# Finer-grained overlap at two phase boundaries of a hybrid GLA/pool block kernel: input projection to output projection, and FFN products to down projection

A Trainium2 kernel in raw Bass, reviewed for correctness before it was run.

## The reference

~~~python
import jax, jax.numpy as jnp
from jax import lax
import numpy as np
D_MODEL = 2048
BATCH = 1
SEQ = 128
DEPTH = 1
DEC_BATCH = 1
DEC_SEQ = 512
PAST_LEN = 128
GRID_W = 64
MIX_WIDTH = D_MODEL
GLA_WIDTH = MIX_WIDTH // 2
POOL_WIDTH = MIX_WIDTH - GLA_WIDTH
GLA_HEADS = 4
GLA_DV = GLA_WIDTH // GLA_HEADS
GLA_DK = GLA_DV // 2
GLA_KEY_WIDTH = GLA_HEADS * GLA_DK
GLA_GATE_RANK = 16
GLA_GATE_TEMP = 16.0
GLA_CHUNK = 64
POOL_WINDOWS = (2, 4, 8, 16)
POOL_GROUPS = len(POOL_WINDOWS)
POOL_GROUP_DIM = POOL_WIDTH // POOL_GROUPS
D_FF = ((8 * D_MODEL + 2) // 3 + 255) // 256 * 256
ALPHA = (2 * DEPTH) ** 0.25
BETA = (8 * DEPTH) ** -0.25
LN_EPS = 1e-5
Q_OFF = 0
K_OFF = Q_OFF + GLA_KEY_WIDTH
V_OFF = K_OFF + GLA_KEY_WIDTH
G_OFF = V_OFF + GLA_WIDTH
AF_OFF = G_OFF + GLA_WIDTH
AB_OFF = AF_OFF + GLA_GATE_RANK
P_OFF = AB_OFF + GLA_GATE_RANK
IN_WIDTH = P_OFF + POOL_WIDTH
kernel_name = 'hymba_gla_pool_dit_step'
def layer_norm(x, g, b):
    xf = x.astype(jnp.float32)
    mu = jnp.mean(xf, axis=-1, keepdims=True)
    var = jnp.mean(jnp.square(xf - mu), axis=-1, keepdims=True)
    y = (xf - mu) * lax.rsqrt(var + LN_EPS) * g.astype(jnp.float32) + b.astype(jnp.float32)
    return y.astype(x.dtype)
def gla_chunked(q, k, v, log_a, s0):
    B, H, L, dk = q.shape
    dv = v.shape[-1]
    n = L // GLA_CHUNK
    r = lambda t: t.reshape(B, H, n, GLA_CHUNK, t.shape[-1])
    q, k, v, log_a = r(q), r(k), r(v), r(log_a)
    b = jnp.cumsum(log_a, axis=3)
    b_last = b[..., -1:, :]
    qe = q * jnp.exp(b)
    ke = k * jnp.exp(-b)
    kd = k * jnp.exp(b_last - b)
    order = jnp.tril(jnp.ones((GLA_CHUNK, GLA_CHUNK), dtype=bool))
    A = jnp.where(order, jnp.einsum('bhncd,bhnsd->bhncs', qe, ke), 0.0)
    o_intra = jnp.einsum('bhncs,bhnsv->bhncv', A, v)
    U = jnp.einsum('bhncd,bhncv->bhndv', kd, v)
    decay = jnp.exp(b_last[..., 0, :])
    def step(S, inp):
        d, u = inp
        return d[..., None] * S + u, S
    s_final, s_before = lax.scan(step, s0, (jnp.moveaxis(decay, 2, 0), jnp.moveaxis(U, 2, 0)))
    s_before = jnp.moveaxis(s_before, 0, 2)
    o = o_intra + jnp.einsum('bhncd,bhndv->bhncv', qe, s_before)
    return o.reshape(B, H, L, dv), s_final
def _window_bounds(n, w):
    idx = jnp.arange(n)
    lo = jnp.clip(idx - w // 2, 0, n)
    hi = jnp.clip(idx - w // 2 + w, 0, n)
    return lo, hi
def pool_1d(p, w):
    L = p.shape[1]
    P = jnp.concatenate([jnp.zeros_like(p[:, :1]), jnp.cumsum(p, axis=1)], axis=1)
    lo, hi = _window_bounds(L, w)
    cnt = (hi - lo).astype(p.dtype)
    return (P[:, hi] - P[:, lo]) / cnt[None, :, None] - p
def pool_2d(p, w):
    B, L, C = p.shape
    rows = L // GRID_W
    g = p.reshape(B, rows, GRID_W, C)
    P = jnp.pad(jnp.cumsum(jnp.cumsum(g, axis=1), axis=2), ((0, 0), (1, 0), (1, 0), (0, 0)))
    lr, hr = _window_bounds(rows, w)
    lc, hc = _window_bounds(GRID_W, w)
    Ph = P[:, hr]
    Pl = P[:, lr]
    s = Ph[:, :, hc] - Pl[:, :, hc] - Ph[:, :, lc] + Pl[:, :, lc]
    cnt = ((hr - lr)[:, None] * (hc - lc)[None, :]).astype(p.dtype)
    return (s / cnt[None, :, :, None] - g).reshape(B, L, C)
def mixer(h, s0_f, s0_b, on_grid, w_in, w_a2, b_a, gla_norm_g, w_pool, pool_scale, w_out):
    B, L, _ = h.shape
    f32 = jnp.float32
    z = h @ w_in
    q, k, v, g, a_f, a_b, p = jnp.split(z, [K_OFF, V_OFF, G_OFF, AF_OFF, AB_OFF, P_OFF], axis=-1)
    heads = lambda t, d: t.astype(f32).reshape(B, L, GLA_HEADS, d).transpose(0, 2, 1, 3)
    q = heads(q, GLA_DK) * (GLA_DK ** -0.5)
    k = heads(k, GLA_DK)
    v = heads(v, GLA_DV)
    log_a_f = heads(jax.nn.log_sigmoid((a_f @ w_a2[0] + b_a[0]).astype(f32)) / GLA_GATE_TEMP, GLA_DK)
    log_a_b = heads(jax.nn.log_sigmoid((a_b @ w_a2[1] + b_a[1]).astype(f32)) / GLA_GATE_TEMP, GLA_DK)
    flip = lambda t: jnp.flip(t, axis=2)
    o_f, s_f = gla_chunked(q, k, v, log_a_f, s0_f.astype(f32))
    o_b, s_b = gla_chunked(flip(q), flip(k), flip(v), flip(log_a_b), s0_b.astype(f32))
    o = (o_f + flip(o_b)).transpose(0, 2, 1, 3)
    o = o * lax.rsqrt(jnp.mean(jnp.square(o), axis=-1, keepdims=True) + LN_EPS)
    o = o * gla_norm_g.astype(f32).reshape(GLA_HEADS, GLA_DV)
    o = o.reshape(B, L, GLA_WIDTH) * jax.nn.silu(g.astype(f32))
    pf = p.astype(f32)
    pool_fn = pool_2d if on_grid else pool_1d
    pooled = jnp.stack([pool_fn(pf[..., i * POOL_GROUP_DIM:(i + 1) * POOL_GROUP_DIM], w)
                        for i, w in enumerate(POOL_WINDOWS)], axis=2)
    y_pool = jnp.einsum('blgc,gcd->blgd', pooled, w_pool).reshape(B, L, POOL_WIDTH)
    y_pool = y_pool * pool_scale.astype(f32)
    mixed = jnp.concatenate([o, y_pool], axis=-1).astype(h.dtype)
    return mixed @ w_out, s_f, s_b
def block(x, mod, s0_f, s0_b, on_grid, w_in, w_a2, b_a, gla_norm_g, w_pool, pool_scale, w_out,
          ln1_g, ln1_b, w_gu, w_down, ln2_g, ln2_b):
    sh1, sc1, g1, sh2, sc2, g2 = jnp.split(mod, 6, axis=-1)
    h = x * (1 + sc1) + sh1
    m, s_f, s_b = mixer(h, s0_f, s0_b, on_grid, w_in, w_a2, b_a, gla_norm_g, w_pool, pool_scale, w_out)
    x = layer_norm(ALPHA * x + g1 * m, ln1_g, ln1_b)
    h = x * (1 + sc2) + sh2
    gate, up = jnp.split(h @ w_gu, 2, axis=-1)
    f = (jax.nn.silu(gate) * up) @ w_down
    x = layer_norm(ALPHA * x + g2 * f, ln2_g, ln2_b)
    return x, s_f, s_b
def setup_inputs(seed: int = 0) -> dict:
    key = jax.random.key(seed)
    ks = jax.random.split(key, 22)
    nrm = lambda k, shape, s: jax.random.normal(k, shape, jnp.float32) * s
    return {
        'x_prompt': nrm(ks[0], (BATCH, SEQ, D_MODEL), 1.0),
        'x_sample': nrm(ks[1], (DEC_BATCH, DEC_SEQ, D_MODEL), 1.0),
        'state_gla': nrm(ks[2], (DEPTH, 2, DEC_BATCH, GLA_HEADS, GLA_DK, GLA_DV), 0.5),
        'c': nrm(ks[3], (DEC_BATCH, D_MODEL), 1.0),
        'c_ctx': nrm(ks[4], (D_MODEL,), 1.0),
        'ln_in_g': 1.0 + nrm(ks[5], (D_MODEL,), 0.05),
        'ln_in_b': nrm(ks[6], (D_MODEL,), 0.02),
        'w_ada': nrm(ks[7], (DEPTH, D_MODEL, 6 * D_MODEL), 0.5 * D_MODEL ** -0.5),
        'b_ada': nrm(ks[8], (DEPTH, 6 * D_MODEL), 0.02),
        'w_in': nrm(ks[9], (DEPTH, D_MODEL, IN_WIDTH), D_MODEL ** -0.5),
        'w_a2': nrm(ks[10], (DEPTH, 2, GLA_GATE_RANK, GLA_KEY_WIDTH), GLA_GATE_RANK ** -0.5),
        'b_a': nrm(ks[11], (DEPTH, 2, GLA_KEY_WIDTH), 0.5),
        'gla_norm_g': 1.0 + nrm(ks[12], (DEPTH, GLA_WIDTH), 0.05),
        'w_pool': nrm(ks[13], (DEPTH, POOL_GROUPS, POOL_GROUP_DIM, POOL_GROUP_DIM), POOL_GROUP_DIM ** -0.5),
        'pool_scale': 1.0 + nrm(ks[14], (DEPTH, POOL_WIDTH), 0.1),
        'w_out': nrm(ks[15], (DEPTH, MIX_WIDTH, D_MODEL), BETA * MIX_WIDTH ** -0.5),
        'ln1_g': 1.0 + nrm(ks[16], (DEPTH, D_MODEL), 0.05),
        'ln1_b': nrm(ks[17], (DEPTH, D_MODEL), 0.02),
        'w_gu': nrm(ks[18], (DEPTH, D_MODEL, 2 * D_FF), D_MODEL ** -0.5),
        'w_down': nrm(ks[19], (DEPTH, D_FF, D_MODEL), BETA * D_FF ** -0.5),
        'ln2_g': 1.0 + nrm(ks[20], (DEPTH, D_MODEL), 0.05),
        'ln2_b': nrm(ks[21], (DEPTH, D_MODEL), 0.02),
    }
def reference(x_prompt, x_sample, state_gla, c, c_ctx, ln_in_g, ln_in_b, w_ada, b_ada, w_in, w_a2,
              b_a, gla_norm_g, w_pool, pool_scale, w_out, ln1_g, ln1_b, w_gu, w_down, ln2_g, ln2_b):
    xp = layer_norm(x_prompt, ln_in_g, ln_in_b)
    xs = layer_norm(x_sample, ln_in_g, ln_in_b)
    zero_state = jnp.zeros((x_prompt.shape[0], GLA_HEADS, GLA_DK, GLA_DV), jnp.float32)
    states = []
    for l in range(DEPTH):
        lw = (w_in[l], w_a2[l], b_a[l], gla_norm_g[l], w_pool[l], pool_scale[l], w_out[l],
              ln1_g[l], ln1_b[l], w_gu[l], w_down[l], ln2_g[l], ln2_b[l])
        mod_ctx = jax.nn.silu(c_ctx) @ w_ada[l] + b_ada[l]
        mod_lat = (jax.nn.silu(c) @ w_ada[l] + b_ada[l])[:, None, :]
        xp, s_f, s_b = block(xp, mod_ctx, zero_state, zero_state, False, *lw)
        states.append(jnp.stack([s_f, s_b], axis=0))
        xs, _, _ = block(xs, mod_lat, state_gla[l, 0], state_gla[l, 1], True, *lw)
    y_prompt = xp
    y_sample = xs
    new_state_gla = jnp.stack(states, axis=0).astype(x_prompt.dtype)
    return (y_prompt, y_sample, new_state_gla)
_drawn_inputs = setup_inputs
def setup_inputs(seed=0):
    import zlib
    import numpy as np
    out = dict(_drawn_inputs(seed))
    spreads = {}
    factors = {'state_gla': 8.0,
     'gla_norm_g': 21.546,
     'pool_scale': 5.799,
     'ln1_b': 2.814,
     'ln2_b': 2.772}
    for name, (base, spread) in spreads.items():
        noise = np.random.default_rng([zlib.crc32(name.encode()), seed]).standard_normal(out[name].shape)
        drawn = base * np.exp(spread * noise) if base else spread * noise
        out[name] = __import__('jax').numpy.asarray(drawn.astype(out[name].dtype))
    for name, factor in factors.items():
        out[name] = (out[name] * factor).astype(out[name].dtype)
    return out
~~~

## The kernel before

This version passed the check below.

Parts that the change does not touch are left out, as marked.

~~~python
import numpy as np
import concourse.bass as bass
from concourse import mybir
F32 = mybir.dt.float32
F32R = mybir.dt.float32r
U32 = mybir.dt.uint32
ALU = mybir.AluOpType
ACT = mybir.ActivationFunctionType
P = 128
D = 2048
KT = D // P
N_PROMPT, N_SAMPLE = 128, 512
T = N_PROMPT + N_SAMPLE
TT = T // P
HALF = T // 2
GRID_W = 64
ROWS = N_SAMPLE // GRID_W
HEADS, DK, DV = 4, 128, 256
KEYW = HEADS * DK
RANK = 16
GATE_TEMP = 16.0
CHUNK = 64
NCH = T // CHUNK
P_CH = N_PROMPT // CHUNK
WINDOWS = (2, 4, 8, 16)
GROUPW = 256
D_FF = 5632
FB = D_FF // P
ALPHA = 2.0 ** 0.25
EPS = 1e-5
UNIT = 2048
N_IN = 33
N_OUT = 16
SC, SH = 0, 1
V_OFF, G_OFF, A_OFF, P_OFF = 1024, 2048, 3072, 3104
K_ARR = 2 * RANK + 1
# ... lines 37 to 49 left out
PLAN = unit_plan()
assert len(PLAN) == N_IN
KG_ORDER = (2, 3, 0, 1)
C_IDENT, C_TRI, C_ONES, C_IND = 0, 128, 384, 512
C_EPS = 516
C_VEC = 517
V_NORM, V_PSC, V_LNIN, V_LN1, V_BADA, V_COND = 0, 8, 16, 48, 80, 144
N_VEC = 176
C_MOD = C_VEC + N_VEC
C_FOLD = C_MOD + 64
C_STAT = C_FOLD + 64
C_MV = C_STAT + 48
C_BL = C_MV + 40
C_DEC = C_BL + NCH
C_SUM = C_DEC + NCH
C_COND = C_SUM + 2
N_PERM = C_COND + 32 * KT
L_Q, L_K, L_V, L_LA, L_E, L_E3 = 0, 640, 1280, 2560, 3200, 3840
L_QE, L_KE, L_ST, L_O, L_AT, L_WA = 4480, 5120, 5760, 8320, 9600, 10240
L_PA, L_PB, L_PC, L_POOLED, L_RC, L_WP, L_STAGE = 10496, 11280, 11920, 12560, 13840, 14480, 14992
PAD = 8
PROW = GRID_W + 2 * PAD
PPR = N_PROMPT + 2 * PAD
S_XT, S_X = 0, 10240
W_U, W_MIX = 0, 10240
W_GATE = (12800, 10240)
X_FIRST, S_TMP = 10240, 15360
D_RAW = 10240
DG = 4
N_DG = FB // DG
HK = KT // 2
VER = HK * HALF
QUAD = HK * P
B11, B21, B22, T2, T3, T4, T1 = range(7)
X_SLOT = {B21: 0, B22: 2, T2: 1, T3: 3}
SLOT_AFTER = (B21, T2, B22, T3)
N_PROD = 7 * FB
A11, A12, A21, A22, S1 = range(5)
W_OF = (A11, A12, A12, A11, A21, A22, S1)
TURN_A, TURN_B = (0, 6, 7, 5), (2, 3, 4)
LOW = 16384
PRO_ROW, PRO_TMP = 0, 1024
H_RING, H_ROW = 0, 2048
F_A, F_B, F_SIL, F_HF = 0, 640, 960, 1280
G_GATE, G_BIAS, G_LN = 0, 1024, 1536
HIGH = 2560
STEP = 2048
SECTIONS = ((1, SC), (0, SH))
FIRST_STEPS = 32
RING = 3
ADA = [(2, "row", 0), (4, "col", SC), (3, "col", SH), (5, "row", 1)]
X_AFTER = {0: 1, 1: 2, 3: 3, 5: 4}
TURN_AFTER = {0: 0, 1: 1, 3: 2, 4: 3, 6: 4}
N_ADA = 16
ADA_STEPS = 4 * N_ADA
ADA_FROM, ADA_TO = 8, 88
# ... lines 106 to 160 left out
FILLS = []
SCHEDULE = add_pairs(make_schedule(), FILLS)
USES = {(kind, a, b): uses for kind, a, b, uses in SCHEDULE}
# ... lines 164 to 171 left out
STAGE = stage_uses()
STAGE_AT = {key: i for i, key in enumerate(STAGE)}
def spills_before(i, slot):
    return sum(1 for k in range(i) if k % 2 == slot and STAGE[k][0] != "v")
def chunk_order(d):
# ... lines 177 to 185 left out
FINAL = 9
def backbone(nc, x_all, state_gla, w_ada, w_in_b, wa2, w_pool_l, w_out, w_gu_b, w_down, consts,
             vecs, rcnt, rows, y_all, new_state):
    xn_d = nc.dram_tensor("normed_scratch", (TT, P, D), F32, kind="Internal").ap()
    hid_d = nc.dram_tensor("hidden_scratch", (FB, P, T), F32, kind="Internal").ap()
    mix_d = nc.dram_tensor("mixed_scratch", (KT, P, T), F32, kind="Internal").ap()
    gs_d = nc.dram_tensor("silu_g_scratch", (8, P, T), F32, kind="Internal").ap()
    mod_d = nc.dram_tensor("gates_scratch", (2, 2, D), F32, kind="Internal").ap()
# ... lines 194 to 198 left out
    perm = nc.alloc_sbuf_tensor("perm", [P, N_PERM], F32)
    with nc.sbuf_tensor("x_raw", [P, 2 * KT * T], F32) as x_raw:
        pass
    first_ring = x_raw[:, KT * T:2 * KT * T]
    x_hi = nc.alloc_sbuf_tensor("x_hi", [P, KT, T], F32R)
    x_lo = nc.alloc_sbuf_tensor("x_lo", [P, KT, T], F32R)
    raw_w = nc.alloc_sbuf_tensor("raw_w", [P, 2, UNIT], F32)
    w_hi = nc.alloc_sbuf_tensor("w_hi", [P, 2, UNIT], F32R)
    w_lo = nc.alloc_sbuf_tensor("w_lo", [P, 2, UNIT], F32R)
    with nc.sbuf_tensor("low", [P, LOW], F32) as low:
        pass
    low_r = nc.alloc_sbuf_tensor("low_r", [P, LOW], F32R)
    high = nc.alloc_sbuf_tensor("high", [P, HIGH], F32)
    ps = nc.alloc_psum_tensor("ps", [P, 8, 512], F32)
    flat_ps = ps[:, :, :].rearrange("p b c -> p (b c)")
    def sem(name):
        return nc.alloc_semaphore(name)
# ... lines 216 to 247 left out
    FIRST_USES = [[i for i in range(FIRST_STEPS) if first_slot_of(i) == n] for n in range(7)]
# ... lines 249 to 254 left out
    raw_flat = raw_w[:, :, :].rearrange("p s c -> p (s c)")
    def version(v, part, k):
        if v == B11:
            at = X_FIRST + VER * part + HALF * k
# ... lines 259 to 262 left out
        return u_half[:, part, HK * (v - T4) + k]
    def whole(v, part):
        if v == B11:
            return low_r[:, X_FIRST + VER * part:X_FIRST + VER * part + VER]
        if v in X_SLOT:
            return x_flat[part][:, VER * X_SLOT[v]:VER * X_SLOT[v] + VER]
        return u_half[:, part, HK * (v - T4):HK * (v - T4) + HK]
    def raw_version(v, part=1):
        if v in X_SLOT:
            at = KT * T * part + VER * X_SLOT[v]
# ... lines 273 to 276 left out
    h11, h12, h21, h22 = high[:, 0:VER], raw_version(T2, 0), raw_version(T3, 0), raw_version(B22)
    def weight(part, n):
        s = (n + 2) % 4
        return w_slots[part][:, QUAD * s:QUAD * s + QUAD]
# ... lines 281 to 328 left out
    final_state = sem("final_state")
    state_out = sem("state_out")
    squared = sem("squared")
    rms_done = sem("rms_done")
    o_normed = sem("o_normed")
    o_out = sem("o_out")
    staged = sem("staged")
    spilled = [sem("spilled0"), sem("spilled1")]
    pads_zero = sem("pads_zero")
    pa_ready = sem("pa_ready")
    pooled = sem("pooled")
    pool_in = sem("pool_in")
    ada_in = [sem(f"ada_in{i}") for i in range(RING)]
    ada_used = sem("ada_used")
    ada_row = sem("ada_row")
    row_out = sem("row_out")
    mix_in = [sem("mix_in0"), sem("mix_in1")]
    mix_split = sem("mix_split")
    u_in = sem("u_in")
    res_gain = sem("res_gain")
    gate_in = [sem("gate_in0"), sem("gate_in1")]
    out_filled = sem("out_filled")
    out_evac = sem("out_evac")
    ln1_moments = sem("ln1_moments")
    ln1_rstd = sem("ln1_rstd")
    scaled = sem("scaled")
    ln1_scale = sem("ln1_scale")
    ln1_normed = sem("ln1_normed")
    xn_out = sem("xn_out")
    turned2 = sem("turned2")
    h11_ready = sem("h11_ready")
# ... lines 360 to 398 left out
    OUT_ACC = TT * 4
    FU = N_IN + N_OUT
# ... lines 401 to 407 left out
    def _(sp):
        sp.dma_start(perm[:, 0:C_VEC], consts).then_inc(consts_in, 16)
        sp.dma_start(vec(0, N_VEC), vecs).then_inc(consts_in, 16)
        def load_x(t):
            if t >= 3:
                sp.wait_ge(turned, 4 * (t - 2))
            sp.dma_start(lo(S_X + (t % 3) * D, D), x_t[t]).then_inc(x_in[t % 3], 16)
        def load_first(i):
            n = first_slot_of(i)
# ... lines 417 to 421 left out
            group, part = SECTIONS[i // 4 % 2][0], i // 8
            sp.dma_start(first_slot(n), w_ada_v[group, part, i % 4]).then_inc(first_in[n], 16)
        def load_unit(u, src):
            if u >= 2:
# ... lines 426 to 440 left out
        load_unit(2, w_in_b[2])
        sp.wait_ge(h_split, KT)
        for i in range(RING):
            load_ada(i)
        for kind, a, b, uses in SCHEDULE:
# ... lines 446 to 454 left out
            elif kind == "row_store":
                x, k = USES["adasum", a, 0][0]
                sp.wait_ge(drained[x], k + 1)
                sp.dma_start(mod_d[ADA[a // 4][2], :, (a % 4) * 512:(a % 4) * 512 + 512],
                             high[0:2, H_ROW:H_ROW + 512]).then_inc(row_out, 16)
            elif kind == "wa":
                if a:
# ... lines 462 to 470 left out
            elif kind == "final":
                sp.wait_ge(final_state, g + 1)
                sp.dma_start(new_state[b, a], lo(L_ST + FINAL * 256, 256)).then_inc(state_out, 16)
            elif kind == "o_store":
                sp.wait_ge(o_normed, 2 * a + 2)
                sp.dma_start(mix_d[2 * a:2 * a + 2].rearrange("j p c -> p j c"),
                             lo(L_O, 2 * T).rearrange("p (j c) -> p j c", j=2)).then_inc(o_out, 16)
            elif kind == "main" and b == 3 and PLAN[a][0] == "p" and PLAN[a][2] == 0:
                g = PLAN[a][1]
                if g:
                    for x, k in USES["poolmm", g - 1, 0]:
                        sp.wait_ge(filled[x], k + 1)
                else:
                    sp.wait_ge(ada_used, ADA_STEPS)
                sp.dma_start(lo(L_RC, T), rcnt[g:g + 1, :].to_broadcast([P, T])).then_inc(pool_in, 16)
                sp.dma_start(lo(L_WP, 512).rearrange("p (c d) -> p c d", c=2),
                             w_pool_l[g]).then_inc(pool_in, 16)
        def load_mix(i):
            kt = KG_ORDER[i // 4] * 4 + i % 4
            base = W_MIX + (i % 2) * 2 * T
            if i >= 2:
                sp.wait_ge(mix_split, i - 1)
            sp.dma_start(lo(base, T), mix_d[kt]).then_inc(mix_in[i % 2], 16)
            if kt < 8:
                sp.dma_start(lo(base + T, T), gs_d[kt]).then_inc(mix_in[i % 2], 16)
        def load_gates(nb):
            base = W_GATE[nb % 2]
            if nb >= 2:
                sp.wait_ge(out_evac, TT * (nb - 1))
            c = slice(nb * 512, nb * 512 + 512)
            for i in range(2):
                sp.dma_start(lo(base + 512 * i, 512),
                             mod_d[0, i:i + 1, c].to_broadcast([P, 512])).then_inc(gate_in[nb % 2], 16)
            for i, row in enumerate((6, 0, 1)):
                sp.dma_start(lo(base + 1024 + 512 * i, 512),
                             rows[row:row + 1, c].to_broadcast([P, 512])).then_inc(gate_in[nb % 2], 16)
        n_out = spills_before(len(STAGE), 0), spills_before(len(STAGE), 1)
        sp.wait_ge(pooled, 8)
        for x, k in USES["poolmm", 3, 0]:
            sp.wait_ge(filled[x], k + 1)
        for x in range(2):
            sp.wait_ge(spilled[x], 16 * n_out[x])
        sp.wait_ge(o_out, 16 * HEADS)
        sp.wait_ge(row_out, 16 * 8)
        sp.wait_ge(state_out, 16 * 2 * HEADS)
        load_mix(0)
        load_mix(1)
        for x in range(2):
            sp.wait_ge(drained[x], FILLS[x])
        sp.dma_start(u_acc, x_all.rearrange("(t p) c -> p t c", p=P)).then_inc(u_in, 16)
        load_gates(0)
        for i in range(2, N_OUT):
            for m in range(4 * i - 6, min(4 * i - 2, KT)):
                load_mix(m)
            load_unit(N_IN + i, w_out_v[i // 4, KG_ORDER[i % 4]])
            if i == 5:
                sp.wait_ge(mix_split, KT)
            if i in (5, 7, 11):
                load_gates((i + 1) // 4 if i > 5 else 1)
        def load_quad(b, q):
            unit, half = 2 * b + q // 2, q % 2
            if b:
                sp.wait_ge(prod_split, 7 * (b - 1) + (4, 3, 5, 6)[q])
            else:
                sp.wait_ge(split_done, FU - 1 if q >= A21 else FU)
            sp.dma_start(quad(q), w_gu_b[unit, :, QUAD * half:QUAD * half + QUAD]).then_inc(quad_in[q], 16)
        for q in (A21, A22, A11, A12):
            load_quad(0, q)
        for t in range(TT):
            sp.wait_ge(ln1_normed, t + 1)
            sp.dma_start(xn_d[t], u_acc[:, t, :]).then_inc(xn_out, 16)
        def load_hid(j):
            if j < 2:
                sp.wait_ge(prod_done, N_PROD - 7 + B11 + 1)
            else:
                sp.wait_ge(hid_split, j - 1)
            if j < N_DG:
                for x in range(2):
                    sp.wait_ge(hid_out[x], 16 * (j + 1) * DG // 2)
            sp.dma_start(hid_raw(j), hid_d[DG * (j % N_DG):DG * (j % N_DG) + DG].rearrange(
                "k p c -> p k c")).then_inc(hid_in[j % 2], 16)
        def load_down(j):
            if j < 2:
                sp.wait_ge(prod_split, N_PROD - 7 + (4 if j == 0 else 6))
            else:
                sp.wait_ge(split_done, FU + j - 1)
            sp.dma_start(raw_w[:, j % 2, :], w_down_v[j // N_DG, j % N_DG]).then_inc(down_in[j % 2], 16)
        def store_hid(b):
            sp.wait_ge(gated, 2 * b + 2)
            sp.dma_start(hid_d[b], high[:, F_HF + T * (b % 2):F_HF + T * (b % 2) + T]).then_inc(hid_out[b % 2], 16)
        def load_down_rows(nb):
            if nb == 0:
                for x in range(2):
                    sp.wait_ge(hid_out[x], 16 * FB // 2)
            else:
                sp.wait_ge(down_evac, TT * nb)
            c = slice(nb * 512, nb * 512 + 512)
            for i in range(2):
                sp.dma_start(high[:, G_GATE + 512 * i:G_GATE + 512 * i + 512],
                             mod_d[1, i:i + 1, c].to_broadcast([P, 512])).then_inc(down_gates_in, 16)
            sp.dma_start(high[:, G_BIAS:G_BIAS + 512],
                         rows[7:8, c].to_broadcast([P, 512])).then_inc(down_gates_in, 16)
            for i in range(2):
                sp.dma_start(high[:, G_LN + 512 * i:G_LN + 512 * i + 512],
                             rows[2 + i:3 + i, c].to_broadcast([P, 512])).then_inc(down_gates_in, 16)
        for b in range(1, FB):
            load_quad(b, A12)
            load_quad(b, A11)
            if b >= 2:
                store_hid(b - 2)
            load_quad(b, A21)
            load_quad(b, A22)
        load_down(0)
        load_hid(0)
        load_down(1)
        load_hid(1)
        for b in range(FB - 2, FB):
            store_hid(b)
        load_down_rows(0)
        sp.wait_ge(prod_done, N_PROD)
        sp.wait_ge(xn_out, 16 * TT)
        sp.dma_start(u_acc, xn_d.rearrange("t p c -> p t c")).then_inc(xn_in, 16)
        for j in range(4 * N_DG):
            if j + 2 < 4 * N_DG:
                load_hid(j + 2)
                load_down(j + 2)
            if j % N_DG == 2 and j // N_DG:
                load_down_rows(j // N_DG)
        for i in range(2):
            sp.wait_ge(split_done, FU + 4 * N_DG - 1 + i)
            sp.dma_start(raw_w[:, i, :], rows[4 + i:5 + i, :].to_broadcast([P, D])).then_inc(tail_rows_in, 16)
        for t in range(TT):
            sp.wait_ge(y_done, t + 1)
            sp.dma_start(y_t[t], u_acc[:, t, :]).then_inc(y_out, 16)
        sp.wait_ge(y_out, 16 * TT)
    @block.gpsimd
    def _(pool):
        nc.gpsimd.memset(cols(C_COND, 32 * KT), 0.0).then_inc(cond_zero, 1)
        pool.wait_ge(h_split, KT)
        nc.gpsimd.memset(low[2 * RANK:K_ARR, L_AT:L_AT + T], 1.0).then_inc(ones_row, 1)
        pool.wait_ge(ada_used, ADA_STEPS)
        nc.gpsimd.memset(lo(L_PA, PPR + ROWS * PROW), 0.0).then_inc(pads_zero, 1)
        for b in range(FB):
            pool.wait_ge(quad_in[A21], 16 * (b + 1))
            pool.wait_ge(quad_in[A22], 16 * (b + 1))
            if b:
                pool.wait_ge(prod_split, 7 * b)
            else:
                pool.wait_ge(mix_split, KT)
            nc.gpsimd.tensor_tensor(quad(S1), quad(A21), quad(A22), ALU.add).then_inc(s1_formed, 1)
            pool.wait_ge(quad_in[A11], 16 * (b + 1))
# ... lines 622 to 635 left out
    def _(act):
        steps = [0]
        def link(ins):
            steps[0] += 1
            ins.then_inc(act_step, 1)
            act.wait_ge(act_step, steps[0])
        def split_in(u):
            s = u % 2
            act.wait_ge(raw_in[s], 16 * (u // 2 + 1))
            if u >= 2:
                act.wait_ge(unit_used, u - 1)
            nc.scalar.activation(w_hi[:, s, :], raw_w[:, s, :], ACT.Copy).then_inc(w_hi_done, 1)
        act.wait_ge(consts_in, 32)
# ... lines 649 to 692 left out
        def stage_free(i):
# ... lines 694 to 699 left out
            else:
                act.wait_ge(spilled[i % 2], 16 * spills_before(i - 1, i % 2))
        def evac(n):
            kind, h, j, _ = PLAN[n]
            act.wait_ge(unit_used, n + 1)
            if n == 0:
                act.wait_ge(h_split, KT)
            if kind == "a":
                for half in range(2):
# ... lines 709 to 726 left out
            elif kind == "g":
# ... lines 728 to 732 left out
                act.wait_ge(zin_evac, n + 1)
                act.dma_start(gs_d[2 * h + j], stage_slot(i)).then_inc(spilled[i % 2], 16)
            else:
                act.wait_ge(pads_zero, 1)
# ... lines 737 to 748 left out
        for kind, a, b, uses in SCHEDULE:
# ... lines 750 to 753 left out
            elif kind == "vT":
# ... lines 755 to 759 left out
                nc.scalar.activation(tiles(lo(L_V, TT * DV), DV)[:, :, b * P:(b + 1) * P],
                                     tiles(pair(x)), ACT.Copy).then_inc(drained[x], 1)
            elif kind == "gate":
                x, k = uses[0]
                e = lo(L_E, T)
                act.wait_ge(gate_split, g + 1)
                nc.scalar.activation(e, pair(x), ACT.Abs).then_inc(drained[x], 1)
                act.wait_ge(drained[x], k + 1)
                link(nc.scalar.activation(e, e, ACT.Exp, scale=-1.0))
                nc.scalar.activation(e, e, ACT.Ln, bias=1.0).then_inc(softplus, 1)
            elif kind == "cum":
# ... lines 771 to 776 left out
                nc.scalar.activation(lo(L_E, T), pair(x), ACT.Exp,
                                     scale=-1.0).then_inc(drained[x], 1)
            elif kind == "score":
                x, k = uses[1]
                act.wait_ge(filled[x], k + 1)
                nc.scalar.activation(lo(L_LA, T), pair(x), ACT.Copy).then_inc(drained[x], 1)
            elif kind == "square":
                for x, k in USES["mix", a, 1]:
                    act.wait_ge(drained[x], k + 1)
                nc.scalar.activation(lo(L_E, 2 * T), lo(L_O, 2 * T), ACT.Square).then_inc(squared, 1)
            elif kind == "norm":
                x, k = uses[0]
                act.wait_ge(filled[x], k + 1)
                nc.scalar.activation(lo(L_LA, T), pair(x), ACT.Ln, scale=1.0 / DV,
                                     bias=cols(C_EPS, 1)).then_inc(drained[x], 1)
                act.wait_ge(drained[x], k + 1)
                nc.scalar.activation(lo(L_LA, T), lo(L_LA, T), ACT.Exp, scale=-0.5).then_inc(rms_done, 1)
            elif kind == "poolmm":
                for blk, (x, k) in enumerate(uses):
# ... lines 796 to 798 left out
                    nc.scalar.activation(stage_slot(i), pair(x), ACT.Copy,
                                         scale=vec(V_PSC + 2 * a + blk, 1)).then_inc(drained[x], 1)
                    act.wait_ge(drained[x], k + 1)
                    act.dma_start(mix_d[8 + 2 * a + blk], stage_slot(i)).then_inc(spilled[i % 2], 16)
            elif kind == "adarow":
                act.wait_ge(ada_used, 4 * a + 4)
                rows_out = sum(1 for i in range(a) if ADA[i // 4][1] == "row")
                if a and ADA[(a - 1) // 4][1] == "row":
                    act.wait_ge(row_out, 16 * rows_out)
                elif a:
                    xx, kk = USES["adacol", a - 1, 0][0]
                    act.wait_ge(filled[xx], kk + 1)
                nc.scalar.activation(high[:, H_ROW:H_ROW + 512], ps[:, 3, :], ACT.Copy).then_inc(ada_row, 1)
            elif kind == "adasum":
                x, k = uses[0]
                act.wait_ge(filled[x], k + 1)
                nc.scalar.activation(high[0:2, H_ROW:H_ROW + 512], pair(x, 512)[0:2, :],
                                     ACT.Copy).then_inc(drained[x], 1)
        act.wait_ge(u_in, 16)
        for t in range(TT):
            nc.scalar.activation(u_acc[:, t, :], u_acc[:, t, :], ACT.Identity, bias=mv(TT + t, 3),
                                 scale=mv(TT + t, 2)).then_inc(x_normed, 1)
        for u in range(N_IN + 2, FU):
            split_in(u)
        def prod_round(n):
            b, i = divmod(n, 7)
            if n < 4:
                act.wait_ge(unit_used, FU - 1 if n < 2 else FU)
            else:
                act.wait_ge(prod_done, n - 3)
            if i < 2:
                act.wait_ge(quad_in[i], 16 * (b + 1))
            elif i == 2:
                act.wait_ge(s4_formed, b + 1)
            elif i == 3:
# ... lines 834 to 866 left out
        act.wait_ge(folded, 5)
        act.wait_ge(unit_used, FU)
        for k in range(HK):
            fold_low(k, 0, h21, h21_ready)
# ... lines 871 to 891 left out
        def hid_round(j):
            act.wait_ge(hid_in[j % 2], 16 * (j // 2 + 1))
            if j < 4:
                act.wait_ge(prod_done, N_PROD - 7 + SLOT_AFTER[j] + 1)
            else:
                act.wait_ge(down_used, j - 3)
            nc.scalar.activation(hid_slot(x_hi, j), hid_raw(j), ACT.Copy).then_inc(hid_hi, 1)
        def down_round(j):
            act.wait_ge(down_in[j % 2], 16 * (j // 2 + 1))
            if j < 2:
                act.wait_ge(prod_done, N_PROD - 2 + 2 * j)
            else:
                act.wait_ge(down_used, j - 1)
            nc.scalar.activation(w_hi[:, (j + 1) % 2, :], raw_w[:, j % 2, :], ACT.Copy).then_inc(down_hi, 1)
        for n in range(N_PROD):
            b, i = divmod(n, 7)
            if i == 1:
                act.wait_ge(prod_done, n)
                if b == 0:
                    act.wait_ge(t_formed, 1)
# ... lines 912 to 934 left out
    def _(dve):
        steps = [0]
        def link(ins):
            steps[0] += 1
            ins.then_inc(dve_step, 1)
            dve.wait_ge(dve_step, steps[0])
        def split_rest(u):
            s = u % 2
            dve.wait_ge(w_hi_done, u + 1)
# ... lines 944 to 1051 left out
        for kind, a, b, uses in SCHEDULE:
# ... lines 1053 to 1073 left out
            elif kind == "cum":
# ... lines 1075 to 1085 left out
                nc.vector.tensor_tensor(lo(L_E3, T), lo(L_K, T), lo(L_E3, T), ALU.mult).then_inc(kd_done, 1)
                dve.wait_ge(drained[x], k + 1)
                nc.vector.tensor_tensor(lo(L_KE, T), lo(L_K, T), lo(L_E, T), ALU.mult).then_inc(ke_done, 1)
            elif kind == "score":
# ... lines 1090 to 1093 left out
                mask = tri(b).bitcast(U32).unsqueeze(1).to_broadcast([P, TT, P])
                nc.vector.copy_predicated(tiles(lo(L_E3, T)), mask, tiles(pair(xa))).then_inc(drained[xa], 1)
            elif kind == "outer":
                pr, sa = chunk_order(b)
# ... lines 1098 to 1100 left out
                if g:
                    dve.wait_ge(state_out, 16 * g)
                dve.wait_ge(state_in, 16 * (g + 1))
                for i, c in enumerate(order):
# ... lines 1105 to 1118 left out
                    elif i % 4 == 3 or i == len(order) - 1:
                        ins.then_inc(drained[x], 1)
                        dve.wait_ge(drained[x], k + 1)
                    else:
                        link(ins)
            elif kind == "mix":
                for dv, (x, k) in enumerate(uses):
                    o = lo(L_O + dv * T, T)
                    dve.wait_ge(filled[x], k + 1)
                    if b == 0:
                        if a:
                            dve.wait_ge(o_out, 16 * a)
                        nc.vector.tensor_copy(o, pair(x)).then_inc(drained[x], 1)
                    else:
                        xx, kk = USES["mix", a, 0][dv]
                        dve.wait_ge(drained[xx], kk + 1)
                        nc.vector.tensor_tensor(o, o, pair(x), ALU.add).then_inc(drained[x], 1)
            elif kind == "norm":
                dve.wait_ge(rms_done, a + 1)
                for dv in range(2):
                    o = lo(L_O + dv * T, T)
                    nc.vector.scalar_tensor_tensor(o, o, vec(V_NORM + 2 * a + dv, 1), lo(L_LA, T),
                                                   ALU.mult, ALU.mult).then_inc(o_normed, 1)
                heads_normed += 1
            elif kind == "pool":
                n = [i for i, p in enumerate(PLAN) if p[:3] == ("p", a, b)][0]
                dve.wait_ge(zin_evac, n + 1)
                pool_tile(a, b)
        n_in = [0, 0]
        split_rest(N_IN + 1)
        dve.wait_ge(unit_used, N_IN)
        for i in range(KT):
            kt = KG_ORDER[i // 4] * 4 + i % 4
            base = W_MIX + (i % 2) * 2 * T
            n_in[i % 2] += 32 if kt < 8 else 16
            dve.wait_ge(mix_in[i % 2], n_in[i % 2])
            if kt < 8:
                link(nc.vector.tensor_tensor(lo(base, T), lo(base, T), lo(base + T, T), ALU.mult))
            split_tile(lo(base, T), kt, mix_split)
            if i in (7, 11):
                split_rest(N_IN + 2 + (i - 7) // 4)
        def prod_rest(n):
            dve.wait_ge(prod_hi, n + 1)
            nc.vector.tensor_tensor(weight(1, n), quad(W_OF[n % 7]), weight(0, n).bitcast(F32),
                                    ALU.subtract).then_inc(prod_split, 1)
        xa, ka = USES["adacol", 11, 0][0]
        dve.wait_ge(drained[xa], ka + 1)
        fold_norm(V_LN1, 0, KT)
        stat1 = cols(C_COND, 24 * TT).rearrange("p (t c) -> p t c", t=TT)
        for nb in range(4):
            base = W_GATE[nb % 2]
            dve.wait_ge(gate_in[nb % 2], 80 * (nb // 2 + 1))
            for i in range(2):
# ... lines 1172 to 1188 left out
            for t in range(TT):
# ... lines 1190 to 1195 left out
                else:
                    dve.wait_ge(unit_used, N_IN + 4 * nb + 4)
                link(nc.vector.tensor_tensor(acc, acc, gate, ALU.mult))
                nc.vector.scalar_tensor_tensor(blk, blk, ALPHA, acc, ALU.mult, ALU.add).then_inc(out_evac, 1)
# ... lines 1200 to 1228 left out
        for c in range(2):
            part = slice(c * VER // 2, (c + 1) * VER // 2)
            version_rest(whole(B11, 1)[:, part], h11[:, part], whole(B11, 0)[:, part], c + 1)
        dve.wait_ge(unit_used, FU)
        for k in range(HK):
            fold_high(k, 1, h12, h12_ready)
        dve.wait_ge(h12_ready, HK)
        dve.wait_ge(turned2, 4 * HK)
        dve.wait_ge(xn_out, 16 * TT)
        difference(raw_version(T1), by_token(h12), by_token(h11))
        version_rest(whole(B21, 1), h21, whole(B21, 0), 3)
# ... lines 1240 to 1264 left out
        def post(m):
# ... lines 1266 to 1271 left out
            if i == 2:
                return
            dve.wait_ge(prod_done, m + 1)
            if i == 1:
                dve.wait_ge(first_copy, b + 1)
# ... lines 1277 to 1312 left out
        for nb in range(4):
            at = G_GATE
            for g in range(N_DG):
                j = N_DG * nb + g
                if j + 2 < 4 * N_DG:
                    hid_rest(j + 2)
                if g == 6:
                    dve.wait_ge(down_gates_in, 80 * (nb + 1))
                    for i in range(2):
                        row = high[:, at + 512 * i:at + 512 * i + 512]
                        nc.vector.tensor_tensor(row, row, high[:, G_BIAS:G_BIAS + 512],
                                                ALU.add).then_inc(down_gates, 1)
                    dve.wait_ge(down_gates, 2 * nb + 2)
                    dve.wait_ge(xn_in, 16)
                    for t in range(TT):
                        blk = u_acc[:, t, nb * 512:nb * 512 + 512]
                        nc.vector.tensor_tensor(blk, blk, high[:, G_LN:G_LN + 512],
                                                ALU.mult).then_inc(ln1_gained, 1)
                    for t in range(TT):
                        blk = u_acc[:, t, nb * 512:nb * 512 + 512]
                        dve.wait_ge(ln1_gained, TT * nb + t + 1)
                        ins = nc.vector.tensor_tensor(blk, blk, high[:, G_LN + 512:G_LN + 1024], ALU.add)
                    link(ins)
            for t in range(TT):
                i = TT * nb + t
                gate = high[:, at + (0 if t == 0 else 512):at + (0 if t == 0 else 512) + 512]
                blk = u_acc[:, t, nb * 512:nb * 512 + 512]
                acc = ps[:, (i + 5) % 8, :]
                if t < TT - 1:
                    dve.wait_ge(down_filled, (TT - 1) * nb + t + 1)
                else:
                    dve.wait_ge(down_used, N_DG * (nb + 1))
                link(nc.vector.tensor_tensor(acc, acc, gate, ALU.mult))
                nc.vector.scalar_tensor_tensor(blk, blk, ALPHA, acc, ALU.mult, ALU.add).then_inc(down_evac, 1)
# ... lines 1347 to 1363 left out
    def _(pe):
# ... lines 1365 to 1371 left out
                    pe.wait_ge(turned_out, 4 * t + b - 1)
                for k in range(4):
                    c = (4 * b + k) * P
                    ins = nc.tensor.transpose(ps[:, 4 + b % 2, k * P:(k + 1) * P],
                                              lo(S_X + (t % 3) * D + c, P), ident)
                ins.then_inc(turned, 1)
        def ada_step(bank, tile, m, done):
            for j in range(4):
                ins = mm(ps[32 * j:32 * j + 32, bank, :], cond_pad[:, 4 * m + j, :], tile[:, j, :],
                         start=m == 0, stop=m == 3)
            ins.then_inc(done, 1)
        def main_part(n, b):
            for half in range(2):
                for k in range(4 * b, 4 * b + 4):
                    wh = w_hi[:, n % 2, k * P:(k + 1) * P]
                    wl = w_lo[:, n % 2, k * P:(k + 1) * P]
                    out = ps[:, main_bank(n, half), 0:HALF]
                    xh = x_hi[:, k, half * HALF:(half + 1) * HALF]
                    xl = x_lo[:, k, half * HALF:(half + 1) * HALF]
                    if n < 2 and half == 0:
                        pe.wait_ge(h_split, k + 1)
                    if n >= 2 and k == 0:
                        i = 2 * (n - 2) + half
                        pe.wait_ge(zin_evac, 1 if i < 2 else 2 if i == 2 else 3 + (i - 3) // 2)
                    mm(out, wh, xh, start=k == 0, stop=False)
                    mm(out, wh, xl, start=False, stop=False)
                    ins = mm(out, wl, xh, start=False, stop=k == KT - 1)
            if b == 3:
                ins.then_inc(unit_used, 1)
        def first_cols(i):
            pe.wait_ge(mod_rows, i + 1)
            pe.wait_ge(sums_ready, 1)
            if i < 2:
                pe.wait_ge(turned_out, 4 * TT)
            else:
                pe.wait_ge(mod_cols, i - 1)
            for k in range(4):
                c = PRO_ROW + 512 * (i % 2) + k * P
                ins = mm(ps[:, 4 + i % 2, 2 * k:2 * k + 2], high[:, c:c + P], group_sum,
                         start=True, stop=True)
            ins.then_inc(mod_turned, 1)
        used = [0] * 7
# ... lines 1414 to 1443 left out
        def take(x, k):
            if k:
                pe.wait_ge(drained[x], k)
        for kind, a, b, uses in SCHEDULE:
            g = scan_index(a, b) if kind in ("gate", "cum", "score", "outer", "mix") else 0
# ... lines 1449 to 1499 left out
            elif kind == "outer":
                xs, ks = USES["score", a, b][1]
                pe.wait_ge(drained[xs], ks + 1)
                for xv, kv in (USES["vT", a, 0][0], USES["vT", a, 1][0]):
                    pe.wait_ge(drained[xv], kv + 1)
                pr, sa = chunk_order(b)
                order = pr + sa[:-1]
# ... lines 1507 to 1516 left out
            elif kind == "mix":
                slots = state_slot(b)
                xs, ks = USES["score", a, b][0]
                pe.wait_ge(drained[xs], ks + 1)
                for xo, ko in USES["outer", a, b]:
                    pe.wait_ge(drained[xo], ko + 1)
                for dv, (x, k) in enumerate(uses):
                    take(x, k)
# ... lines 1525 to 1557 left out
            elif kind == "adacol":
# ... lines 1559 to 1564 left out
                ins.then_inc(filled[x], 1)
        pe.wait_ge(zin_evac, N_IN)
        for x in range(2):
            pe.wait_ge(drained[x], FILLS[x])
        for nb in range(4):
            for kg in range(4):
# ... lines 1571 to 1573 left out
                for t in range(TT):
# ... lines 1575 to 1591 left out
                    elif t == TT - 1:
                        ins.then_inc(unit_used, 1)
        def turn_half(bank, kt, half):
            out = ps[:, bank, 0:HALF]
            c = kt * P
# ... lines 1597 to 1643 left out
        for n in range(N_PROD):
# ... lines 1645 to 1647 left out
            for k in range(HK):
# ... lines 1649 to 1656 left out
                ins = mm(prod_bank(n), wl, version(v, 0, k), start=False, stop=k == HK - 1)
            ins.then_inc(prod_done, 1)
        for nb in range(4):
            for g in range(N_DG):
                j = N_DG * nb + g
                s = (j + 1) % 2
                pe.wait_ge(split_done, FU + j + 1)
                pe.wait_ge(hid_split, j + 1)
                if j == 0:
                    pe.wait_ge(posted, 4 * FB - 3)
                if j == N_DG:
                    pe.wait_ge(posted, 4 * FB)
                for t in range(TT):
                    i = TT * nb + t
# ... lines 1671 to 1705 left out
def kernel(x_prompt, x_sample, state_gla, c, c_ctx, ln_in_g, ln_in_b, w_ada, b_ada, w_in, w_a2, b_a,
# ... lines 1707 to 1746 left out
    args = {n: nc.dram_tensor(n, a.shape, F32, kind="ExternalInput").ap() for n, a in arrays.items()}
    args["y_all"] = nc.dram_tensor("y_all", (T, D), F32, kind="ExternalOutput").ap()
    args["new_state"] = nc.dram_tensor("new_state", (2, HEADS, DK, DV), F32, kind="ExternalOutput").ap()
# ... lines 1750 to 1754 left out
~~~

## The change

The change shortens two stalls between phases. The last input-projection unit now visits its K-tiles in `KG_ORDER` and signals each quarter, so the vector engine can overwrite those activation tiles with mixer output while the unit still runs. Each mixed-tile load waits only for its own spill, and the residual input arrives in five row-tile DMAs issued behind the first output-weight loads. Later, the normalised residual is fetched one 512-column block at a time together with that block's gate rows, so the down projection's first loads no longer queue behind one large transfer.

~~~diff
--- before.py
+++ after.py
@@ -337,15 +337,16 @@
     pads_zero = sem("pads_zero")
     pa_ready = sem("pa_ready")
     pooled = sem("pooled")
     pool_in = sem("pool_in")
+    last_part = sem("last_part")
     ada_in = [sem(f"ada_in{i}") for i in range(RING)]
     ada_used = sem("ada_used")
     ada_row = sem("ada_row")
     row_out = sem("row_out")
     mix_in = [sem("mix_in0"), sem("mix_in1")]
     mix_split = sem("mix_split")
-    u_in = sem("u_in")
+    u_in = [sem("u_in0"), sem("u_in1")]
     res_gain = sem("res_gain")
     gate_in = [sem("gate_in0"), sem("gate_in1")]
     out_filled = sem("out_filled")
     out_evac = sem("out_evac")
@@ -489,8 +490,13 @@
             kt = KG_ORDER[i // 4] * 4 + i % 4
             base = W_MIX + (i % 2) * 2 * T
             if i >= 2:
                 sp.wait_ge(mix_split, i - 1)
+            key = ("g", kt // 2, kt % 2) if kt < 8 else ("y", kt // 2 - 4, kt % 2)
+            at = STAGE_AT[key]
+            sp.wait_ge(spilled[at % 2], 16 * spills_before(at + 1, at % 2))
+            if kt < 8:
+                sp.wait_ge(o_out, 16 * (kt // 2 + 1))
             sp.dma_start(lo(base, T), mix_d[kt]).then_inc(mix_in[i % 2], 16)
             if kt < 8:
                 sp.dma_start(lo(base + T, T), gs_d[kt]).then_inc(mix_in[i % 2], 16)
         def load_gates(nb):
@@ -507,23 +513,26 @@
         n_out = spills_before(len(STAGE), 0), spills_before(len(STAGE), 1)
         sp.wait_ge(pooled, 8)
         for x, k in USES["poolmm", 3, 0]:
             sp.wait_ge(filled[x], k + 1)
-        for x in range(2):
-            sp.wait_ge(spilled[x], 16 * n_out[x])
-        sp.wait_ge(o_out, 16 * HEADS)
-        sp.wait_ge(row_out, 16 * 8)
-        sp.wait_ge(state_out, 16 * 2 * HEADS)
         load_mix(0)
         load_mix(1)
-        for x in range(2):
-            sp.wait_ge(drained[x], FILLS[x])
-        sp.dma_start(u_acc, x_all.rearrange("(t p) c -> p t c", p=P)).then_inc(u_in, 16)
-        load_gates(0)
         for i in range(2, N_OUT):
             for m in range(4 * i - 6, min(4 * i - 2, KT)):
                 load_mix(m)
             load_unit(N_IN + i, w_out_v[i // 4, KG_ORDER[i % 4]])
+            if i == 3:
+                for x in range(2):
+                    sp.wait_ge(spilled[x], 16 * n_out[x])
+                    sp.wait_ge(drained[x], FILLS[x])
+                sp.wait_ge(o_out, 16 * HEADS)
+                sp.wait_ge(row_out, 16 * 8)
+                sp.wait_ge(state_out, 16 * 2 * HEADS)
+            if i in (3, 4):
+                for t in range(2 * i - 6, 3 * i - 7):
+                    sp.dma_start(u_acc[:, t, :], x_t[t]).then_inc(u_in[i - 3], 16)
+            if i == 4:
+                load_gates(0)
             if i == 5:
                 sp.wait_ge(mix_split, KT)
             if i in (5, 7, 11):
                 load_gates((i + 1) // 4 if i > 5 else 1)
@@ -561,11 +570,14 @@
         def load_down_rows(nb):
             if nb == 0:
                 for x in range(2):
                     sp.wait_ge(hid_out[x], 16 * FB // 2)
+                sp.wait_ge(prod_done, N_PROD)
+                sp.wait_ge(xn_out, 16 * TT)
             else:
                 sp.wait_ge(down_evac, TT * nb)
             c = slice(nb * 512, nb * 512 + 512)
+            sp.dma_start(u_acc[:, :, c], xn_d.rearrange("t p c -> p t c")[:, :, c]).then_inc(xn_in, 16)
             for i in range(2):
                 sp.dma_start(high[:, G_GATE + 512 * i:G_GATE + 512 * i + 512],
                              mod_d[1, i:i + 1, c].to_broadcast([P, 512])).then_inc(down_gates_in, 16)
             sp.dma_start(high[:, G_BIAS:G_BIAS + 512],
@@ -583,19 +595,16 @@
         load_down(0)
         load_hid(0)
         load_down(1)
         load_hid(1)
-        for b in range(FB - 2, FB):
-            store_hid(b)
-        load_down_rows(0)
-        sp.wait_ge(prod_done, N_PROD)
-        sp.wait_ge(xn_out, 16 * TT)
-        sp.dma_start(u_acc, xn_d.rearrange("t p c -> p t c")).then_inc(xn_in, 16)
+        store_hid(FB - 2)
         for j in range(4 * N_DG):
             if j + 2 < 4 * N_DG:
                 load_hid(j + 2)
                 load_down(j + 2)
-            if j % N_DG == 2 and j // N_DG:
+            if j == 0:
+                store_hid(FB - 1)
+            if j % N_DG == 2:
                 load_down_rows(j // N_DG)
         for i in range(2):
             sp.wait_ge(split_done, FU + 4 * N_DG - 1 + i)
             sp.dma_start(raw_w[:, i, :], rows[4 + i:5 + i, :].to_broadcast([P, D])).then_inc(tail_rows_in, 16)
@@ -813,13 +822,15 @@
                 x, k = uses[0]
                 act.wait_ge(filled[x], k + 1)
                 nc.scalar.activation(high[0:2, H_ROW:H_ROW + 512], pair(x, 512)[0:2, :],
                                      ACT.Copy).then_inc(drained[x], 1)
-        act.wait_ge(u_in, 16)
+        split_in(N_IN + 2)
+        split_in(N_IN + 3)
         for t in range(TT):
+            act.wait_ge(u_in[0 if t < 2 else 1], 32 if t < 2 else 48)
             nc.scalar.activation(u_acc[:, t, :], u_acc[:, t, :], ACT.Identity, bias=mv(TT + t, 3),
                                  scale=mv(TT + t, 2)).then_inc(x_normed, 1)
-        for u in range(N_IN + 2, FU):
+        for u in range(N_IN + 4, FU):
             split_in(u)
         def prod_round(n):
             b, i = divmod(n, 7)
             if n < 4:
@@ -1144,20 +1155,22 @@
                 n = [i for i, p in enumerate(PLAN) if p[:3] == ("p", a, b)][0]
                 dve.wait_ge(zin_evac, n + 1)
                 pool_tile(a, b)
         n_in = [0, 0]
-        split_rest(N_IN + 1)
-        dve.wait_ge(unit_used, N_IN)
         for i in range(KT):
             kt = KG_ORDER[i // 4] * 4 + i % 4
+            if i == KT - 4:
+                dve.wait_ge(unit_used, N_IN)
+            elif i % 4 == 0:
+                dve.wait_ge(last_part, i // 4 + 1)
             base = W_MIX + (i % 2) * 2 * T
             n_in[i % 2] += 32 if kt < 8 else 16
             dve.wait_ge(mix_in[i % 2], n_in[i % 2])
             if kt < 8:
                 link(nc.vector.tensor_tensor(lo(base, T), lo(base, T), lo(base + T, T), ALU.mult))
             split_tile(lo(base, T), kt, mix_split)
-            if i in (7, 11):
-                split_rest(N_IN + 2 + (i - 7) // 4)
+            if i in (5, 9, 13):
+                split_rest(N_IN + 1 + (i - 5) // 4)
         def prod_rest(n):
             dve.wait_ge(prod_hi, n + 1)
             nc.vector.tensor_tensor(weight(1, n), quad(W_OF[n % 7]), weight(0, n).bitcast(F32),
                                     ALU.subtract).then_inc(prod_split, 1)
@@ -1322,9 +1335,9 @@
                         row = high[:, at + 512 * i:at + 512 * i + 512]
                         nc.vector.tensor_tensor(row, row, high[:, G_BIAS:G_BIAS + 512],
                                                 ALU.add).then_inc(down_gates, 1)
                     dve.wait_ge(down_gates, 2 * nb + 2)
-                    dve.wait_ge(xn_in, 16)
+                    dve.wait_ge(xn_in, 16 * (nb + 1))
                     for t in range(TT):
                         blk = u_acc[:, t, nb * 512:nb * 512 + 512]
                         nc.vector.tensor_tensor(blk, blk, high[:, G_LN:G_LN + 512],
                                                 ALU.mult).then_inc(ln1_gained, 1)
@@ -1380,25 +1393,29 @@
                 ins = mm(ps[32 * j:32 * j + 32, bank, :], cond_pad[:, 4 * m + j, :], tile[:, j, :],
                          start=m == 0, stop=m == 3)
             ins.then_inc(done, 1)
         def main_part(n, b):
+            part = KG_ORDER[b] if n == N_IN - 1 else b
             for half in range(2):
-                for k in range(4 * b, 4 * b + 4):
+                for k in range(4 * part, 4 * part + 4):
+                    first, last = b == 0 and k % 4 == 0, b == 3 and k % 4 == 3
                     wh = w_hi[:, n % 2, k * P:(k + 1) * P]
                     wl = w_lo[:, n % 2, k * P:(k + 1) * P]
                     out = ps[:, main_bank(n, half), 0:HALF]
                     xh = x_hi[:, k, half * HALF:(half + 1) * HALF]
                     xl = x_lo[:, k, half * HALF:(half + 1) * HALF]
                     if n < 2 and half == 0:
                         pe.wait_ge(h_split, k + 1)
-                    if n >= 2 and k == 0:
+                    if n >= 2 and first:
                         i = 2 * (n - 2) + half
                         pe.wait_ge(zin_evac, 1 if i < 2 else 2 if i == 2 else 3 + (i - 3) // 2)
-                    mm(out, wh, xh, start=k == 0, stop=False)
+                    mm(out, wh, xh, start=first, stop=False)
                     mm(out, wh, xl, start=False, stop=False)
-                    ins = mm(out, wl, xh, start=False, stop=k == KT - 1)
+                    ins = mm(out, wl, xh, start=False, stop=last)
             if b == 3:
                 ins.then_inc(unit_used, 1)
+            elif n == N_IN - 1:
+                ins.then_inc(last_part, 1)
         def first_cols(i):
             pe.wait_ge(mod_rows, i + 1)
             pe.wait_ge(sums_ready, 1)
             if i < 2:
~~~

## The check

The check is the build for the chip, then a run in the instruction-level simulator with its race detector on. The run must end, and the outputs must be finite and agree with the reference within bounds. The ways it can end:

A. it passes
B. a data race: two accesses to the same memory (SBUF, PSUM or DRAM) that nothing orders, a PSUM bank conflict among them
C. a semaphore race: a wait that different increments can meet, or an increment or clear that is not ordered with a wait and can change what the wait sees
D. deadlock or hang: instructions wait on each other for ever, whether the build finds the cycle, the simulator stops, or the run times out
E. NaN or inf turns up in an output or on the way
F. wrong values: finite, but they differ from the reference by more than the check allows
G. a read of memory that was never written or still holds another tile's data, or an access out of bounds
H. the build refuses the kernel: no space, an operand or instruction that the hardware rules do not allow, or a check of the builder such as low-precision accumulation
I. the chip stops the program with an error

## The review, before the run

**Overwriting `x_hi`/`x_lo` during unit 32 (most delicate).**
- PE reads k-tiles in the order `part = KG_ORDER[b]`, which is 8–11, 12–15, 0–3, 4–7.
- DVE writes `kt = KG_ORDER[i // 4] * 4 + i % 4`, the same order.
- Its waits are `last_part` ≥ 1, 2, 3 at i = 0, 4, 8, and `unit_used` ≥ 33 at i = 12.
- `last_part` is incremented on the final matmul of half 1, for b = 0..2 only, so three increments meet three waits. PE completes in order, so earlier units and half 0 are covered.
- `first` and `last` give one start and one stop per half under both orders. The bank wait on `zin_evac` moved to `first`. Only fp32 summation order changes.

**DRAM read-after-write in `load_mix`.**
- For kt ≥ 8 the key `("y", kt // 2 - 4, kt % 2)` inverts `mix_d[8 + 2 * a + blk]`. For kt < 8, `("g", kt // 2, kt % 2)` inverts `gs_d[2 * h + j]`.
- `spills_before(at + 1, at % 2)` counts the spill itself.
- The intermediate wait is unambiguous, because `stage_free` makes ACT wait for slot use i−2 before filling use i. Two spills never share a semaphore in flight.
- `o_out` is serial too, since DVE waits `16 * a` before writing head a's `L_O`.
- The literal `"y"` key is built in lines not shown.

**SBUF reuse in `low`.**
- Mix slots cover 10240–12800, over `L_WA`, `L_PA`, `L_PB`, `L_PC` and the start of `L_POOLED`.
- `pooled` ≥ 8 and the fills of `poolmm` 3 are still waited for. SP has also passed `o_normed` ≥ 8 in its schedule loop, so the gate weights are dead.
- Stage slots start at 14992, clear of the mix slots.
- `u_acc` (0–10240) and gate slot 0 (12800–15360) are loaded only after the i == 3 block, which waits for all spills, `drained`, `o_out`, `row_out` and `state_out`.

**Deadlock trace, SP / ACT / DVE / PE.**
- SP i=2: mixes 2–5 need `mix_split` up to 4. Unit 35 needs `split_done` 34, already given in the schedule loop.
- DVE i=5: `split_rest(34)` needs ACT `split_in(34)`, which needs `unit_used` 33. Nothing there depends on the mix.
- SP i=3: mix 9 needs `mix_split` 8, and DVE's inputs 6 and 7 were issued earlier. Unit 36 needs `split_done` 35, from DVE i=5.
- ACT `split_in(35)` needs `unit_used` 34. PE's unit 33 needs, of the waits inside its loop, only `mix_split` 4 and `split_done` 34.
- ACT `split_in(36)` needs unit 36 loaded, which SP issues before its u loads, and `unit_used` 35. PE's unit 34 needs `mix_split` 8.
- DVE i=9 and i=13 split units 35 and 36. SP i=4 and i=5 then load 37 and 38.
- Split units 34–36 match the old set, so the later loop starts in the same state. No cycle found.

**u loads.** `range(2 * i - 6, 3 * i - 7)` gives t = 0,1 and then 2,3,4. The increments are 32 and 48, matching ACT's waits.

**Down phase.**
- `load_down_rows(0)` now waits for `hid_out`, `prod_done` N_PROD and `xn_out`, the guards the full load had. Every column arrives no earlier in dependency order.
- `xn_in` grows by 16 per nb and DVE waits `16 * (nb + 1)`. The next load waits `down_evac`, which follows DVE's wait, so increments never mix.
- Each block is read only after its own load. Both AP sides are [128, 5, 512].
- `store_hid(43)` moves behind `load_hid(2)` and `load_down(2)`. These need `hid_split` 1, `hid_out` 96 and down unit 0 split, none of which needs that store.
- `load_hid(10)`, which needs every `hid_out`, is issued at j = 8. DVE first needs the gate rows at g = 6, and SP issues them at j = 2.

**Least trusted place.** The mix phase now overlaps unit 32 and its spills. It is safe only if `split_tile` has no hidden scratch near `S_TMP`, which overlaps the stage slots. Its call passes its source explicitly, which suggests it has none.

Chances: A 86%, B 4%, C 2%, D 4%, E 0.5%, F 1.5%, G 0.5%, H 1%, I 0.5%.

Forecast: A

## The result

The version passed the check. It also gave the right result on a Trainium2 chip.

## An earlier try

An earlier version of this change failed with a semaphore race:

~~~text
SemaphoreRace: Activation (I-2555) waits for semaphore $172 u_in >= 16, which can be met by SP (I-445) (incremented it to 16) and also by SP (I-446) (incremented it to 32): on hardware the wait may pass after either.
~~~

From that version to this one:

~~~diff
--- before.py
+++ after.py
@@ -339,19 +339,19 @@
     pooled = sem("pooled")
     pool_in = sem("pool_in")
     last_part = sem("last_part")
     ada_in = [sem(f"ada_in{i}") for i in range(RING)]
     ada_used = sem("ada_used")
     ada_row = sem("ada_row")
     row_out = sem("row_out")
     mix_in = [sem("mix_in0"), sem("mix_in1")]
     mix_split = sem("mix_split")
-    u_in = sem("u_in")
+    u_in = [sem("u_in0"), sem("u_in1")]
     res_gain = sem("res_gain")
     gate_in = [sem("gate_in0"), sem("gate_in1")]
     out_filled = sem("out_filled")
     out_evac = sem("out_evac")
     ln1_moments = sem("ln1_moments")
     ln1_rstd = sem("ln1_rstd")
     scaled = sem("scaled")
     ln1_scale = sem("ln1_scale")
     ln1_normed = sem("ln1_normed")
@@ -523,19 +523,19 @@
             if i == 3:
                 for x in range(2):
                     sp.wait_ge(spilled[x], 16 * n_out[x])
                     sp.wait_ge(drained[x], FILLS[x])
                 sp.wait_ge(o_out, 16 * HEADS)
                 sp.wait_ge(row_out, 16 * 8)
                 sp.wait_ge(state_out, 16 * 2 * HEADS)
             if i in (3, 4):
                 for t in range(2 * i - 6, 3 * i - 7):
-                    sp.dma_start(u_acc[:, t, :], x_t[t]).then_inc(u_in, 16)
+                    sp.dma_start(u_acc[:, t, :], x_t[t]).then_inc(u_in[i - 3], 16)
             if i == 4:
                 load_gates(0)
             if i == 5:
                 sp.wait_ge(mix_split, KT)
             if i in (5, 7, 11):
                 load_gates((i + 1) // 4 if i > 5 else 1)
         def load_quad(b, q):
             unit, half = 2 * b + q // 2, q % 2
             if b:
@@ -820,19 +820,19 @@
                 nc.scalar.activation(high[:, H_ROW:H_ROW + 512], ps[:, 3, :], ACT.Copy).then_inc(ada_row, 1)
             elif kind == "adasum":
                 x, k = uses[0]
                 act.wait_ge(filled[x], k + 1)
                 nc.scalar.activation(high[0:2, H_ROW:H_ROW + 512], pair(x, 512)[0:2, :],
                                      ACT.Copy).then_inc(drained[x], 1)
         split_in(N_IN + 2)
         split_in(N_IN + 3)
         for t in range(TT):
-            act.wait_ge(u_in, 16 * (t + 1))
+            act.wait_ge(u_in[0 if t < 2 else 1], 32 if t < 2 else 48)
             nc.scalar.activation(u_acc[:, t, :], u_acc[:, t, :], ACT.Identity, bias=mv(TT + t, 3),
                                  scale=mv(TT + t, 2)).then_inc(x_normed, 1)
         for u in range(N_IN + 4, FU):
             split_in(u)
         def prod_round(n):
             b, i = divmod(n, 7)
             if n < 4:
                 act.wait_ge(unit_used, FU - 1 if n < 2 else FU)
             else:
~~~

## Which parts matter

Each of these was run through the same check:

- the change without its part at lines 1326 to 1401 (from `dve.wait_ge(xn_in, 16)`) of the kernel before: deadlocked ("DeadlockException: Deadlock detected! / simulate(): machine quiescent with 40 timeline(s) still parked — deadlock: /   core 0 I-1230: parked on SemWait { wait: SyncWait { sync_type: semaphore, id: 195, ant_name: Some("quad_in2"), wait_mode: sem_ge_imm, wait_value: Some(16), wait_reg: None }, receive_overhead_ns: 8 }")

## Why

The version passed in the simulator with the race detector on. The earlier try and the run with a part left out bear on two places. The rest is read from the code.

**Residual loads, decided by the earlier try.** With one `u_in` and `act.wait_ge(u_in, 16 * (t + 1))`, the wait for 16 could be met by either of two SP transfers. SP issues them back to back, and nothing makes row tile 0 land before row tile 1.

The passing form sends t = 0, 1 to `u_in[0]` and t = 2, 3, 4 to `u_in[1]`, and ACT waits for `32 if t < 2 else 48`. Each value is the full total of its semaphore, so every transfer of the group must have landed.

`xn_in` may stay a single semaphore. SP passes `sp.wait_ge(down_evac, TT * nb)` before load nb. Those evacuations come after DVE's wait for the previous load, so only one transfer is outstanding at any wait.

**Overwriting the activations during unit 32, partly decided by the run without lines 1326 to 1401.** That run drops the `xn_in` wait change and the whole change to PE's `main_part`: the visiting order, the flags and `ins.then_inc(last_part, 1)`.
- DVE, at trip i = 0, waits for `last_part` ≥ 1 before its first `split_tile`. No increment is left to meet that wait.
- SP, at trip i = 2, calls `load_mix(2)`, which waits for `mix_split` ≥ 1. This stands before `load_quad(0, q)` in SP's code.
- GpSimd, at trip b = 0, waits for `quad_in[A21]` ≥ 16. That matches the printed `quad_in2`.

So GpSimd waits on SP, SP on DVE, and DVE on a missing increment. The report prints only one of the 40 parked timelines, the wait on `quad_in2`, so these links come from the code.

In the passing version, PE's `KG_ORDER[b]` matches DVE's `KG_ORDER[i // 4] * 4 + i % 4`. The last four tiles wait for `unit_used`. Had PE kept the plain order with the same increments, DVE could overwrite k-tiles 8–11 when PE had read only 0–3 (not run).

**The accumulation flags.** `first` and `last` follow visiting order. Left at `start=k == 0`, the start would fall in the third quarter of unit 32 and discard the sums of k = 8–15 (not run). The PSUM page of the Trainium skill says that a starting matmul overwrites. The `zin_evac` wait moved to `first` for the same reason: it must come before the first write to the bank.

**Reading spilled tiles from DRAM.** `spills_before(at + 1, at % 2)` includes the tile's own spill. With `at` it would not, and the load could pass the store (not run). `stage_free` makes ACT wait for the spills of that slot through use i − 2, so spills on one semaphore do not overlap.

**Order on ACT.** `split_in(N_IN + 2)` and `split_in(N_IN + 3)` now come before the `u_in` waits. Suppose they came after. ACT would wait for `u_in[1]` before splitting unit 35, while SP issues t = 2..4 only after `load_unit(37)`, which reuses unit 35's raw slot. That would deadlock (not run; the wait inside `load_unit` is left out above).

**The last hidden store.** `store_hid(FB - 1)` is at j = 0, ahead of `load_down_rows(0)` at j = 2, which waits for every `hid_out`. After it, SP would wait for its own later store (not run).

**Not settled.** No run isolates the `xn_in` change, since the run above stops earlier. No run tests the visiting order or the flags separately, and no timing is shown.

## On a chip

The version gave the right result on a Trainium2 chip, but whether other timings would too is not something that one such run shows. The DMA page of the Trainium skill says that up to 16 DMA engines each add to the semaphore as their own share lands, and that with two DMAs on one semaphore a partial count can pass early. Waiting for the full 32 and 48 closes that for `u_in`; this rests on that page and the code.

## The review in hindsight

The forecast was right. Three steps decided it: matching PE's visiting order to DVE's overwrite order, finding three `last_part` increments for three waits, and tracing SP, ACT, DVE and PE through trips i = 2 to 5. The run with PE's increments removed deadlocked, which confirms that `last_part` is load-bearing.

One step is right but gives no reason. The bullet on the residual loads says "The increments are 32 and 48, matching ACT's waits." The waits do equal the totals, and that is what closes the earlier try's race: each wait needs the whole total of its semaphore, so no subset of the transfers can meet it. The bullet does not say so. In the earlier try, `16 * (t + 1)` reached the total of the one semaphore only at the last wait, and the wait for 16 failed with a semaphore race. The review spelled out the question of mixed increments for `spilled` ("Two spills never share a semaphore in flight") and for `xn_in` ("so increments never mix"), but not for `u_in`, the semaphore where it had mattered.

The place it trusted least, a hidden scratch in `split_tile`, showed no conflict in the run.

## What to carry to other kernels

When one large DMA is split into several on one semaphore, matching counts is not enough: a wait for a partial count can be met by a different transfer. Check that each wait needs the full total of the transfers outstanding on its semaphore, with a separate semaphore for each group that is waited for separately while another group is outstanding, or that only one transfer is outstanding at a time. When a consumer is released part by part, find the producer's increment for every new wait; with PE's increments removed, the machine stopped and the printed wait was on another semaphore, `quad_in2`. When a reduction's visiting order changes, tie the start flag and the bank wait to the first visit and not to index 0, because a starting matmul overwrites.
